# A change to a kernel

A Trainium2 kernel in raw Bass. Each change is traced through the code before it is run; then its result is given, and at the end why.

## The inputs

From the reference program:

~~~python
D_MODEL = 1024
BATCH = 1
SEQ = 256
DEPTH = 2
DEC_BATCH = 1
DEC_SEQ = 1024
PAST_LEN = 512
GRID_W = 64
HEAD_DIM = 64
NA_HEADS = 4
NA_KH = 8
NA_KW = 16
DIFF_HEADS = 4
DIFF_QK_DIM = 32
DIFF_V_DIM = 2 * DIFF_QK_DIM
FNET_GROUPS = 4
FNET_GROUP_DIM = 64
SWA_HEADS = 4
SWA_KV_HEADS = 2
SWA_WINDOW = 128
D_FF = 4 * D_MODEL
Q_BLOCK = 128
ROPE_BASE = 10000.0
NORM_EPS = 1e-6
NEG_INF = -1e30
NA_WIDTH = NA_HEADS * HEAD_DIM
DIFF_QK_WIDTH = DIFF_HEADS * 2 * DIFF_QK_DIM
DIFF_WIDTH = DIFF_HEADS * DIFF_V_DIM
FNET_WIDTH = FNET_GROUPS * FNET_GROUP_DIM
SWA_WIDTH = SWA_HEADS * HEAD_DIM
SWA_KV_WIDTH = SWA_KV_HEADS * HEAD_DIM
MIX_WIDTH = NA_WIDTH + DIFF_WIDTH + FNET_WIDTH + SWA_WIDTH
IN_WIDTH = 3 * NA_WIDTH + 2 * DIFF_QK_WIDTH + DIFF_WIDTH + FNET_WIDTH + SWA_WIDTH + 2 * SWA_KV_WIDTH
kernel_name = 'hybrid_diffusion_prefix_trunk_step'
~~~

The reference program's inputs, by name, type and shape:

~~~text
x_prompt: float32 [1, 256, 1024]
x_sample: float32 [1, 1024, 1024]
cache_na_k: float32 [1, 2, 512, 4, 64]
cache_na_v: float32 [1, 2, 512, 4, 64]
cache_diff_k: float32 [1, 2, 512, 4, 64]
cache_diff_v: float32 [1, 2, 512, 4, 64]
cache_swa_k: float32 [1, 2, 512, 2, 64]
cache_swa_v: float32 [1, 2, 512, 2, 64]
c: float32 [1, 1024]
c_ctx: float32 [1024]
w_ada: float32 [2, 1024, 6144]
b_ada: float32 [2, 6144]
norm1_g: float32 [2, 1024]
norm2_g: float32 [2, 1024]
w_in: float32 [2, 1024, 2304]
na_rpb: float32 [2, 4, 15, 31]
diff_lq1: float32 [2, 32]
diff_lk1: float32 [2, 32]
diff_lq2: float32 [2, 32]
diff_lk2: float32 [2, 32]
diff_subln_g: float32 [2, 64]
w_fourier: float32 [2, 256, 256]
swa_sink: float32 [2, 4]
w_out: float32 [2, 1024, 1024]
w_mlp1: float32 [2, 1024, 4096]
w_mlp2: float32 [2, 4096, 1024]
final_g: float32 [1024]
~~~

## The kernel

This version passes the check below. Parts that the changes do not touch are left out, as marked.

~~~python
import math
from collections import namedtuple
from contextlib import ExitStack
import numpy as np
import concourse.bass as bass
from concourse import mybir
F32 = mybir.dt.float32
F32R = mybir.dt.float32r
ALU = mybir.AluOpType
ACT = mybir.ActivationFunctionType
AX = mybir.AxisListType
P = 128
D = 1024
KT = D // P
SEQ, LAT, PAST, DEPTH = 256, 1024, 512, 2
HALF = LAT // 2
TOK = LAT + SEQ
KEYS = LAT + PAST + SEQ
GRID_W, NA_KH, NA_KW = 64, 8, 16
# ... lines 20 to 27 left out
NCH = len(CHUNKS)
# ... lines 29 to 31 left out
NU_IN, NU_OUT, NB = W_IN // UW, D // UW, D_FF // UW
U_LAYER = NU_IN + NU_OUT + 2 * NB
IN_UNITS = [("t", "A", "q"), ("t", "A", "k"), ("n", "na_v", 0), ("t", "B", "q"), ("t", "B", "k"), ("n", "df_v", 256),
            ("n", "fc", 512), ("t", "D", "q"), ("s", "D", "k")]
# ... lines 36 to 39 left out
def constants():
# ... lines 41 to 44 left out
    c["ones"] = np.ones((P, KEYS), np.float32)
# ... lines 46 to 63 left out
    for kind, d in enumerate((32, HD)):
# ... lines 65 to 97 left out
def attention_jobs():
    jobs, v = [], 0
    for kind, heads in (("B", [(h, s) for h in range(4) for s in range(2)]), ("A", [(h, 0) for h in range(4)]),
                        ("D", [(h, 0) for h in range(4)])):
        for h, s in heads:
            for c in range(NCH):
                jobs.append((kind, h, s, c, v))
            v += 1
    return jobs
def row_pieces(kind, c):
# ... lines 108 to 110 left out
    for t in range(4):
        tt = 4 * c + t
        if kind == "B":
            out += [(t, s, 512 * s, 512, None) for s in range(3)]
        elif kind == "A":
# ... lines 116 to 122 left out
def key_steps(kind, c):
# ... lines 124 to 126 left out
    for kt in range(LAT // P):
        if kind == "B":
            out.append((kt * P, 0, 512, None))
            continue
        if kind == "A":
# ... lines 132 to 134 left out
        if ts:
            q0, n = ts[0] * P, len(ts) * P
            tab = kt if kind == "A" else (4 * c + ts[0] - kt + 1) * P
            out.append((kt * P, q0, n, tab))
    return out
def bias_segments(c, kt, q0, n):
    ts = range(4 * c + q0 // P, 4 * c + (q0 + n) // P)
    runs = [[t for t in ts if at_edge(t) == e] for e in (True, False)]
    return [((r[0] - ts[0]) * P, len(r) * P, table_col(r[0], 2 * kt, True)) for r in runs if r]
JOBS = attention_jobs()
NJ = len(JOBS)
def n_pieces(j):
    return len(row_pieces(JOBS[j][0], JOBS[j][3]))
def n_steps(j):
    return len(key_steps(JOBS[j][0], JOBS[j][3]))
PIECES = sum(n_pieces(j) for j in range(NJ))
STEPS = sum(n_steps(j) for j in range(NJ))
PIECE0 = [sum(n_pieces(i) for i in range(j)) for j in range(NJ + 1)]
STEP0 = [sum(n_steps(i) for i in range(j)) for j in range(NJ + 1)]
NV = NJ // NCH
LAG = 2
ROW_LEAD, PIECE_LEAD, HEAD_LEAD = 3, 5, 8
def piece_slots():
    need = [0] * STEPS
    for j in range(NJ):
        at = STEP0[j] - PIECE_LEAD
        for s in range(max(at, 0), STEPS):
            need[s] = max(need[s], PIECE0[j + 1])
    kinds = [JOBS[j][0] for j in range(NJ) for _ in range(n_steps(j))]
    done = [0] * STEPS
    done[-1] = PIECES
    for s in range(STEPS - 1, 0, -1):
        done[s - 1] = max(need[s - 1], done[s] - (2 if kinds[s] == "A" and s % 2 else 1))
    for v in range(2, NV):
        for s in range(STEP0[(v - 1) * NCH] + HEAD_LEAD):
# ... lines 170 to 173 left out
SLOT_PIECES = [range(max(PIECES_DONE[s - 1] if s else 0, FIRST_PIECES), max(PIECES_DONE[s], FIRST_PIECES)) for s in range(STEPS)]
PIECE_JOB = [(j, p) for j in range(NJ) for p in range(n_pieces(j))]
STEP_JOB = [(j, i) for j in range(NJ) for i in range(n_steps(j))]
def piece_slot(g):
    return next((s for s in range(STEPS) if g in SLOT_PIECES[s]), -1)
MAXIMA_AT = [piece_slot(PIECE0[j + 1] - 1) for j in range(NJ)]
ROW_AT = [-1 if MAXIMA_AT[j] < 0 and j == 0 else max(MAXIMA_AT[j] + 1, STEP0[j] - ROW_LEAD) for j in range(NJ)]
assert all(ROW_AT[j] < STEP0[j] for j in range(NJ)) and sorted(ROW_AT) == ROW_AT
TAKE_AT = [STEP0[j + 1] + LAG for j in range(NJ)]
def in_groups():
    gs = []
    caches = [dict(form="cache", kind=kind, row=rows, unit=-1, col=LAT, n=PAST, dst=("k", kind, rows))
              for kind, rows in (("A", 0), ("A", 128), ("B", 0), ("B", 128), ("D", 0))]
    def columns(u, c):
        form, kind, what = IN_UNITS[u]
        c0, n = CHUNKS[c]
        for m in range(2 if form == "t" else 1):
            rope = kind in "BD" and c < 2
            col = c0 if what == "q" or c < 2 else LAT + PAST
            gs.append(dict(form="rope" if rope else "t", unit=u, m=m, c=c, n=n, col=col, kind=kind,
                           scale=QS if (what == "q" and kind != "B") else 1.0, dst=(what, kind, m * P)))
# ... lines 195 to 197 left out
    for u, (form, kind, what) in enumerate(IN_UNITS):
# ... lines 199 to 201 left out
        if form in "ns" or (form == "t" and what == "k"):
            for t in range(TOK // P):
                if form == "t" and t < LAT // P:
                    continue
                gs.append(dict(form="n", unit=u, t=t, n=UW, nform=form))
        if 2 <= u < 2 + len(caches):
            gs.append(caches[u - 2])
# ... lines 209 to 231 left out
assert _h == NT and GROUPS[-1]["form"] != "rope"
# ... lines 233 to 238 left out
for _g in GROUPS:
    if _g["form"] == "n":
        _g["stored_before"] = _b[_g["ni"] % 2]
        _b[_g["ni"] % 2] += 16 * n_stores(_g)
N_BYTES = _b
FKT = HALF // P
F_DMAS = 14
BIAS_PARTS = [[(a, 0, 1 - a, FULL_ROWS) for a in range(2)] + [(a, INNER0 + (a + w) * GRID_W, 3 + w, NA_KH) for a in range(2)]
              for w in range(2)]
STRIPS = [[(8, 49, 0, 1, NA_KW), (0, 8, 0, 0, NA_KW), (57, 7, 48, 0, NA_KW)],
          [(7, 49, 0, 1, NA_KW), (0, 7, 1, 1, 8), (56, 8, 49, 1, 8), (0, 16, 0, 0, 8), (48, 16, 56, 0, 8)]]
def check_strips():
    col = np.arange(GRID_W)
    cstart = np.clip(col - NA_KW // 2, 0, GRID_W - NA_KW)
    cmask = (col[None, :] >= cstart[:, None]) & (col[None, :] < cstart[:, None] + NA_KW)
    for mask, strips in ((cmask, STRIPS[0]), (cmask.T, STRIPS[1])):
        got = np.zeros_like(mask)
        for o, n, i, st, w in strips:
            for x in range(n):
                got[o + x, i + st * x:i + st * x + w] = True
        assert (got == mask).all()
check_strips()
ADDS = [(j, i) for j in range(NJ) for i, s in enumerate(key_steps(JOBS[j][0], JOBS[j][3])) if s[3] is not None]
ADD_INDEX = {ji: n for n, ji in enumerate(ADDS)}
# ... lines 263 to 270 stand in the diff
FIRST_D = [j[0] for j in JOBS].index("D")
PAIRS = [v for v in range(NV) if JOBS[v * NCH][0] != "B" and JOBS[v * NCH][1] % 2 == 1]
NAO = (len(PAIRS) + 2) * NCH
RECIP_AT = [STEP0[(v + 1) * NCH + 1] - 1 for v in range(NV - 1)]
assert len(set(ROW_AT)) == NJ and len(set(TAKE_AT)) == NJ
PAIR_AT = {STEP0[(v + 1) * NCH + 2] - 1 + c: (v, c) for v in PAIRS if v < NV - 1 for c in range(NCH)}
D_JOBS = [j for j in range(NJ) if JOBS[j][0] == "D"]
T_USES = [sum(1 for i in range(NT) if i % 2 == b) for b in range(2)]
N_USES = [sum(1 for i in range(NN) if i % 2 == b) for b in range(2)]
R_USES = [sum(1 for i in range(NR) if i % 2 == b) for b in range(2)]
UNITS_AT = [(0, 1, 2, 3), (0, 1, 2, 3), (2, 0, 3, 1)]
OUT_GROUPS = [(c, u, m) for c in range(NCH) for u in UNITS_AT[c] for m in range(2)]
OUT_LAST = [2 * (NU_OUT * 2 + UNITS_AT[2].index(u) + 1) for u in range(NU_OUT)]
Q_LAYER = NU_OUT * NCH * 2 + NB * NCH * KT
M_LAYER = NB * NCH * 2
NORMS = 2 * DEPTH + 1
FT = KT * NCH
PHASES = 1
NX = 6 * D // NB
NXB = NX // P
TOE_FIRST, TOE_SECOND = 4 * 3 * 2, 4 * 2
TOE_DMAS = TOE_FIRST + TOE_SECOND
CACHE_AT = [g["i"] for g in GROUPS if g["form"] == "cache"]
U_GROUPS = [[g["i"] for g in GROUPS if g["unit"] == u] for u in range(NU_IN)]
# ... lines 295 to 303 left out
def trunk(nc, I, O):
    ctx = ExitStack()
    ctx.enter_context(nc.allow_non_contiguous_dma(reason="small vectors are laid over the partitions"))
    def sem(name):
        return ctx.enter_context(nc.semaphore(name))
# ... lines 309 to 311 left out
    H0 = X0 + KT * TOK * 4
    W0 = H0 + 2 * KT * TOK * 4
    C0 = W0 + 3 * 16384 + 8192
    cur = {"c": C0}
    def at(name, shape, dt, off):
        size = 4 * int(np.prod(shape[1:]))
        assert off + size <= top, (name, off + size, top)
        return nc.alloc_sbuf_tensor_at(name, shape, dt, offset=off).ap(), off + size
# ... lines 320 to 323 left out
    xT, _ = at("xT", [P, KT, TOK], F32, X0)
    h_hi, _ = at("h_hi", [P, KT, TOK], F32R, H0)
    h_lo, _ = at("h_lo", [P, KT, TOK], F32R, H0 + KT * TOK * 4)
    w_hi, w_lo = [], []
    for s in range(3):
        a, o = at(f"w_hi{s}", [P, 2048], F32R, W0 + s * 16384)
        b, _ = at(f"w_lo{s}", [P, 2048], F32R, o)
        w_hi.append(a)
        w_lo.append(b)
    stage, _ = at("stage", [P, 2048], F32, W0 + 3 * 16384)
# ... lines 334 to 363 left out
    t16 = [at(f"border{i}", [P, 512], F32, W0 + 2048 * i)[0] for i in range(8)]
    temps.append(Temps(t16[0:2], t16[2:4], t16[4], t16[5:7], [t16[7], rstd[1]]))
# ... lines 366 to 375 left out
    assert cur["c"] <= TMP2
# ... lines 377 to 380 left out
    assert cur["c"] <= TMP2
# ... lines 382 to 388 left out
    w_hi.append(a)
    w_lo.append(b)
    ada_w = []
    off = H0
    for s in range(4):
        a, off = at(f"ada_w{s}", [P, KT, 512], F32, off)
        ada_w.append(a)
    m_row, _ = at("m_row", [P, 4, 512], F32, TMP2 + 16384)
    ada_h = [at(f"ada_h{i}", [P, KT // 2, 512], F32, W0 + 32768 + 8192 * i)[0] for i in range(2)]
    x_nat, off = at("x_nat", [P, TOK // P, D], F32, W0)
    cond_t, off = at("cond_t", [P, 3, KT, 2], F32, off)
    assert off <= W0 + 3 * 16384
    off = W0
    dft_t, off = at("dft_t", [P, 2, FKT, HALF], F32, off)
    dft_x, off = at("dft_x", [P, 2, SEQ // P, SEQ], F32, off)
    g_cs, off = at("g_cs", [P, 2, 2, 256], F32, off)
    fc_e, off = at("fc_e", [P, FKT, 256], F32, off)
    fc_x, off = at("fc_x", [P, SEQ // P, 256], F32, off)
    dft_ch, off = at("dft_ch", [P, 2, P], F32, off)
    fc_h, off = at("fc_h", [1, 256], F32, off)
    assert off <= W0 + 2 * 16384
    fc_n, off = at("fc_n", [P, FKT, 256], F32, off)
    f_ab = [at(f"f_ab{2 * x + m}", [P, TOK - HALF], F32, H0 + (x * KT + 6 + m) * TOK * 4 + HALF * 4)[0]
            for x in range(2) for m in range(2)]
    off = H0
    q1, q2, k1, k2, vv = [], [], [], [], []
    for s in range(2):
        for lst, nm, shp, dt in ((q1, "q1", [P, TOK], F32R), (q2, "q2", [96, TOK], F32R), (k1, "k1", [P, KEYS], F32R),
                                 (k2, "k2", [96, KEYS], F32R), (vv, "vv", [P, KEYS // P, P], F32)):
            a, off = at(f"{nm}_{s}", shp, dt, off)
            lst.append(a)
    NP_RING = 5
    prob = []
    for s in range(NP_RING):
        a, off = at(f"prob{s}", [P, 512], F32, off)
        prob.append(a)
    w_f, _ = at("w_f", [P, 2, 256], F32, off)
    off += 3 * 640 * 4
    assert off <= W0
    off = W0
    na_q, na_k = [], []
    for s in range(2):
# ... lines 431 to 437 stand in the diff
    for s in range(2):
        a, off = at(f"sb{s}", [P, 512], F32, off)
        sb.append(a)
    assert off <= C0
    cur["c"] = TMP
    swa_q, swa_k = put("swa_q", [P, 384]), put("swa_k", [P, 384])
    sink_rows = put("sink_rows", [P, 2, P])
    mp = [put(f"mp{i}", [P, 4, 4]) for i in range(2)]
    mcol = [put(f"mcol{i}", [P, 4], F32R) for i in range(2)]
    fc_r, o = at("fc_r", [P, FKT, 256], F32, cur["c"])
    flip, o = at("flip", [P, P], F32, o)
    dft_col, _ = at("dft_col", [P, FKT + 1], F32, o)
    f_col, _ = at("f_col", [P, 2], F32, o + 32)
    cur["c"] += 2 * 640 * 4
    g_neg, _ = at("g_neg", [P, 2, 256], F32, cur["c"])
    junk = put("junk", [P, 2, 384])
    o_raw = [put(f"o_raw{i}", [P, TOK]) for i in range(2)]
    rden = put("rden", [P, TOK])
    den_c, den_1, den_r = put("den_c", [P, TOK // P]), put("den_1", [P, TOK // P]), put("den_r", [P, TOK // P])
    p_sink = put("p_sink", [P, 512])
    sn_t = prob + [p_sink]
    ao_hi = [put(f"ao_hi{i}", [P, 512], F32R) for i in range(NCH)]
    ao_lo = [put(f"ao_lo{i}", [P, 512], F32R) for i in range(NCH)]
    fin_xr = temps[1].xr
    y_nat, _ = at("y_nat", [P, TOK // P, D], F32, W0)
    bank = ctx.enter_context(nc.psum_tensor("bank", [P, 8, 512], F32))
    def scratch(name, shape):
        return nc.dram_tensor(name, shape, F32).ap()
    s_q = {k: scratch(f"s_q{k}", [2, 256, TOK]) for k in "ABD"}
    s_k = {k: scratch(f"s_k{k}", [2, 256 if k != "D" else P, KEYS]) for k in "ABD"}
    s_v = scratch("s_v", [TOK, 1024])
    s_o = scratch("s_o", [2, D, TOK])
    s_den, s_rden = scratch("s_den", [16, TOK]), scratch("s_rden", [16, TOK])
    s_ones = scratch("s_ones", [1, KEYS])
# ... lines 472 to 477 left out
    late_in, zeroed = sem("late_in"), sem("zeroed")
    cond_rdy, cond_e, cond_d = sem("cond_rdy"), sem("cond_e"), sem("cond_d")
    ada_in = [sem(f"ada_in{i}") for i in range(4)]
    ada_rows, ada_copied, ada_cols, ada_mods = sem("ada_rows"), sem("ada_copied"), sem("ada_cols"), sem("ada_mods")
    half_in, half_used = [sem(f"half_in{i}") for i in range(2)], [sem(f"half_used{i}") for i in range(2)]
    bcol_in = sem("bcol_in")
    nx_in, nx_mac, nx_sum, nx_mods = sem("nx_in"), sem("nx_mac"), sem("nx_sum"), sem("nx_mods")
    xt_full, xt_free = sem("xt_full"), sem("xt_free")
    small_in, small_rdy, mod_rdy = sem("small_in"), sem("small_rdy"), sem("mod_rdy")
    stage_full, whi_rdy, wlo_rdy, w_used = sem("stage_full"), sem("whi_rdy"), sem("wlo_rdy"), sem("w_used")
    n_acc = sem("n_acc")
    n_sq, n_squ, n_std, n_rs, n_t, n_hi, n_lo = (sem("n_sq"), sem("n_squ"), sem("n_std"), sem("n_rs"), sem("n_t"),
                                                 sem("n_hi"), sem("n_lo"))
    z_full = sem("z_full")
    zf_rdy, rp_full, rp_1, rp_2, zr_rdy, zhi_rdy, zlo_rdy = (sem("zf_rdy"), sem("rp_full"), sem("rp_1"), sem("rp_2"),
                                                             sem("zr_rdy"), sem("zhi_rdy"), sem("zlo_rdy"))
    z_out = [sem(f"z_out{i}") for i in range(2)]
    vn_rdy = sem("vn_rdy")
    vn_out = [sem(f"vn_out{i}") for i in range(2)]
    rope_in = [sem(f"rope_in{i}") for i in range(2)]
    cache_in = sem("cache_in")
    f_in = sem("f_in")
    f_flip, f_fold = sem("f_flip"), sem("f_fold")
# ... lines 501 to 507 stand in the diff
    b_init = sem("b_init")
    s1_full, s1_max, m_col, m_rowp, m_rdy = sem("s1_full"), sem("s1_max"), sem("m_col"), sem("m_rowp"), sem("m_rdy")
    s2_full, s2_add, p_rdy, pv_done = sem("s2_full"), sem("s2_add"), sem("p_rdy"), sem("pv_done")
    sink_p, o_mul, o_free = sem("sink_p"), sem("o_mul"), sem("o_free")
    den_out, den_in, den_rdy, rden_out, rden_in = (sem("den_out"), sem("den_in"), sem("den_rdy"), sem("rden_out"),
                                                   sem("rden_in"))
    ao_h, ao_l, o_diff = sem("ao_h"), sem("ao_l"), sem("o_diff")
    ao_out = [sem(f"ao_out{i}") for i in range(NCH)]
    den_inv = sem("den_inv")
    sn_sq, sn_full, sn_std, sn_r, sn_o = sem("sn_sq"), sem("sn_full"), sem("sn_std"), sem("sn_r"), sem("sn_o")
    lam_d, lam_e = sem("lam_d"), sem("lam_e")
    o_in = [sem(f"o_in{i}") for i in range(NCH)]
    q_full, q_free = sem("q_full"), sem("q_free")
    p1_full, r_rdy, sqr_rdy, mhi_rdy, mlo_rdy = (sem("p1_full"), sem("r_rdy"), sem("sqr_rdy"), sem("mhi_rdy"),
                                                 sem("mlo_rdy"))
    y_full, y_ev, y_out = sem("y_full"), sem("y_ev"), sem("y_out")
    def pair_index(v, c):
        return (PAIRS.index(v) if v < NV - 1 else NAO // NCH - 1) * NCH + c
    def settle(e):
        e.sem_inc(seen, 1)
    def barrier(e, k):
        settle(e)
        e.drain().then_inc(phase, 1)
# ... lines 531 to 603 left out
    def root(act, nn, c):
# ... lines 605 to 607 left out
        act.activation(temps_of(nn).std[:, :n], bank[:, sum_bank(nn, c), :n], ACT.Sqrt, bias=eps_c, scale=1.0 / D
# ... lines 609 to 660 left out
    def _(sp):
        for dst, src in ((ident, I["k_ident"]), (cond[:, :, 0], I["c"].rearrange("b (k p) -> p (b k)", p=P)),
                         (cond[:, :, 1], I["c_ctx"].rearrange("(k p) -> p k", p=P)), (ones, I["k_ones"][:, 0:P]),
                         (pair, I["k_pair"])):
            sp.dma_start(dst, src).then_inc(const_in, 16)
        for t in range(TOK // P):
# ... lines 667 to 683 left out
        for dst, src in ((headsum, I["k_headsum"]), (swap, I["k_swap"].rearrange("s p n -> p s n")),
                         (fin_a[:, :, 0], I["final_g"].rearrange("(k p) -> p k", p=P))):
            sp.dma_start(dst, src).then_inc(late_in, 16)
        sp.dma_start(s_ones, I["k_ones"][0:1, :]).then_inc(ones_in, 16)
        for l in range(DEPTH):
# ... lines 689 to 692 left out
            for i, nm in enumerate(("diff_lq1", "diff_lk1", "diff_lq2", "diff_lk2")):
                sp.dma_start(lam_v[:, i], bass.AP(tensor=I[nm].tensor, offset=l * 32, ap=[[0, P], [1, 32]])
# ... lines 695 to 707 left out
            cache_src = {"A": I["cache_na_k"], "B": I["cache_diff_k"], "D": I["cache_swa_k"]}
            def store(g):
                if g["form"] != "n":
                    s = g["hi"] % 2
                    sp.wait_ge(zlo_rdy, l * NT + g["hi"] + 1)
                    what, kind, row = g["dst"]
                    dst = (s_q if what == "q" else s_k)[kind]
                    for part, src in ((0, z_hi[s]), (1, z_lo[s])):
                        sp.dma_start(dst[part, row:row + P, g["col"]:g["col"] + g["n"]],
# ... lines 717 to 725 left out
                if t >= LAT // P:
                    r0 = t * P - LAT
                    if name:
                        sp.dma_start(O[name][0, l, r0:r0 + P].rearrange("t h d -> t (h d)"), vn[s]).then_inc(vn_out[s], 16)
                    if form == "s":
                        sp.dma_start(O["o_sw_k"][0, l, r0:r0 + P].rearrange("t h d -> t (h d)"), vn[s][:, 0:P]
                                     ).then_inc(vn_out[s], 16)
                        sp.dma_start(O["o_sw_v"][0, l, r0:r0 + P].rearrange("t h d -> t (h d)"), vn[s][:, P:UW]
                                     ).then_inc(vn_out[s], 16)
            for g in GROUPS:
# ... lines 736 to 748 left out
                if g["form"] == "rope":
# ... lines 750 to 757 left out
                    kd = 0 if g["kind"] == "B" else 1
                    sp.dma_start(rope_t[r % 2], I["k_rope"][kd, :, :, g["c"] * 512:(g["c"] + 1) * 512].rearrange(
                        "s p n -> p s n")).then_inc(rope_in[r % 2], 16)
                if g["i"] >= 1:
                    store(GROUPS[g["i"] - 1])
            store(GROUPS[-1])
            if l == 0:
                sp.wait_ge(ones_in, 16)
            for s in range(2):
                sp.wait_ge(z_out[s], (l + 1) * T_USES[s] * 32)
                settle(sp)
                sp.wait_ge(vn_out[s], (l + 1) * N_BYTES[s])
            barrier(sp, l * PHASES + 1)
            def load_fourier():
                fc = s_v[:, 512:768]
                sp.dma_start(fc_n, fc[0:HALF].rearrange("(t p) n -> p t n", p=P)).then_inc(f_in, 16)
                sp.dma_start(fc_r[:, 0:FKT - 1], fc[HALF + 1:LAT + 1 - P].rearrange("(t p) n -> p t n", p=P)).then_inc(f_in, 16)
                sp.dma_start(fc_r[0:P - 1, FKT - 1], fc[LAT + 1 - P:LAT]).then_inc(f_in, 16)
                sp.dma_start(fc_r[P - 1:P, FKT - 1], fc[0:1]).then_inc(f_in, 16)
                sp.dma_start(flip, I["k_flip"]).then_inc(f_in, 16)
                sp.dma_start(fc_h, fc[HALF:HALF + 1]).then_inc(f_in, 16)
                sp.dma_start(fc_x, fc[LAT:TOK].rearrange("(t p) n -> p t n", p=P)).then_inc(f_in, 16)
                sp.dma_start(w_f, I["w_fourier"][l].rearrange("(k p) n -> p k n", p=P)).then_inc(f_in, 16)
                sp.dma_start(dft_ch, I["k_dft_ch"].rearrange("s p n -> p s n")).then_inc(f_in, 16)
                sp.dma_start(dft_col, I["k_dft_col"]).then_inc(f_in, 16)
            def load_transform(x):
                sp.dma_start(dft_t[:, x], I["k_dft_lat"][x].rearrange("(t p) n -> p t n", p=P)).then_inc(f_in, 16)
# ... lines 785 to 793 stand in the diff
                    parts_q = [(0, 0), (32, 1), (64, 0)]
                    parts_k = [(0, 0), (32, 0), (64, 1)]
                    for (row, part), (rk, pk) in zip(parts_q, parts_k):
                        sp.dma_start(q1[b][row:row + 32].bitcast(F32), s_q["B"][part, r0:r0 + 32]).then_inc(S, 16)
                        sp.dma_start(k1[b][rk:rk + 32].bitcast(F32), s_k["B"][pk, r0:r0 + 32]).then_inc(S, 16)
                    sp.dma_start(k1[b][96:97].bitcast(F32), ones_row(KEYS)).then_inc(S, 16)
                else:
                    r0 = h * 64
                    rk = h * 64 if kind == "A" else (h // 2) * 64
                    for part in range(2):
                        sp.dma_start(q1[b][part * 64:part * 64 + 64].bitcast(F32), s_q[kind][part, r0:r0 + 64]
# ... lines 805 to 811 stand in the diff
                S, vb = rest_in[v % 2], h % 2
                if half == 0:
                    if h >= 2 or kind != "B":
                        sp.wait_ge(pv_done, l * STEPS + STEP0[(v - 1) * NCH])
                    c0 = {"A": h * 64, "B": 256 + h * 64, "D": 896 + (h // 2) * 64}[kind]
                    cache = {"A": I["cache_na_v"], "B": I["cache_diff_v"], "D": I["cache_swa_v"]}[kind]
                    hk = h // 2 if kind == "D" else h
                    vs = slice(vb * 64, vb * 64 + 64)
                    sp.dma_start(vv[vb][:, 0:8, vs], s_v[0:LAT, c0:c0 + 64].rearrange("(t p) d -> p t d", p=P)
                                 ).then_inc(S, 16)
                    sp.dma_start(vv[vb][:, 8:12, vs], cache[0, l, :, hk].rearrange("(t p) d -> p t d", p=P)
                                 ).then_inc(S, 16)
                    sp.dma_start(vv[vb][:, 12:14, vs], s_v[LAT:TOK, c0:c0 + 64].rearrange("(t p) d -> p t d", p=P)
                                 ).then_inc(S, 16)
            def load_bias(h):
                for w, tab, sm in ((0, na_q[h % 2], bq_in[h % 2]), (1, na_k[h % 2], bk_in[h % 2])):
                    for half, c0, r, n in BIAS_PARTS[w]:
                        sp.dma_start(tab[half * 64:half * 64 + 64, c0:c0 + n * GRID_W],
                                     s_toe[l, h, w, :, r * GRID_W:(r + n) * GRID_W]).then_inc(sm, 16)
            stored = [0]
            def denominators_out(v):
                h = JOBS[v * NCH][1]
                d = 64 - 64 * (h % 2)
                sp.wait_ge(o_free, l * NJ + (v + 1) * NCH)
                sp.dma_start(s_den[v:v + 1], o_raw[v % 2][d:d + 1]).then_inc(den_out, 16)
            def denominators_in(v):
                sp.wait_ge(den_out, l * NV * 16 + (v + 1) * 16)
                sp.dma_start(den_c, s_den[v].rearrange("(p t) -> p t", p=P)).then_inc(den_in, 16)
            def reciprocals(v):
                h = JOBS[v * NCH][1]
                o = 64 * (h % 2)
                sp.wait_ge(den_rdy, l * NV + v + 1)
                sp.dma_start(s_rden[v].rearrange("(p t) -> p t", p=P), den_r).then_inc(rden_out, 16)
                sp.wait_ge(rden_out, l * NV * 16 + (v + 1) * 16)
                if v:
                    sp.wait_ge(o_mul, l * NV + v)
                sp.dma_start(rden[o:o + 64], bass.AP(tensor=s_rden.tensor, offset=v * TOK, ap=[[0, 64], [1, TOK]])
                             ).then_inc(rden_in, 16)
            def store_out(kind, h2, c):
                i = stored[0]
                s = i % NCH
                c0, n = CHUNKS[c]
                r0 = {"A": 0, "B": 256, "D": 768}[kind] + h2 * P
                sp.wait_ge(ao_l, l * NAO + i + 1)
                for part, src in ((0, ao_hi[s]), (1, ao_lo[s])):
                    sp.dma_start(s_o[part, r0:r0 + P, c0:c0 + n], src[:, :n].bitcast(F32)).then_inc(ao_out[s], 16)
# ... lines 858 to 870 stand in the diff
                    sp.wait_ge(s2_add, l * NADD + ADD0[v * NCH])
                    load_bias(h + 1)
                if v:
                    denominators_out(v - 1)
                if v + 1 < NV:
                    load_values(v + 1)
                if v:
                    denominators_in(v - 1)
                if v == 1:
                    sp.wait_ge(toe_in, (l + 1) * TOE_DMAS * 16)
                    sp.wait_ge(b_init, l * 4 + 4)
                    settle(sp)
                    load_bias(0)
# ... lines 884 to 891 stand in the diff
                    sp.wait_ge(s2_add, l * NADD + ADD0[FIRST_D])
# ... lines 893 to 898 stand in the diff
            denominators_out(NV - 1)
            denominators_in(NV - 1)
            store_out("B", 0, 0)
            reciprocals(NV - 1)
            for x in range(1, 2 * NCH):
                store_out("B", x % 2, x // 2)
            for cc in range(NCH):
                store_out(JOBS[NJ - 1][0], JOBS[NJ - 1][1] // 2, cc)
            load_unit(sp, l, NU_IN, w_out_v[l, :, :, 0:UW])
            for s in range(NCH):
                sp.wait_ge(ao_out[s], (l + 1) * (NAO // NCH) * 32)
                settle(sp)
            sp.wait_ge(pv_done, (l + 1) * STEPS)
            settle(sp)
            for c, (c0, n) in enumerate(CHUNKS):
                if c == 1:
                    load_unit(sp, l, NU_IN + 1, w_out_v[l, :, :, UW:2 * UW])
                sp.wait_ge(f_o, l * NCH * 2 + (0, 4, 6)[c])
                for part, dst in ((0, h_hi), (1, h_lo)):
                    for k0, k1_ in ((0, 4), (6, 8)):
                        sp.dma_start(dst[:, k0:k1_, c0:c0 + n].bitcast(F32), s_o[part, k0 * P:k1_ * P, c0:c0 + n].rearrange(
                            "(k p) n -> p k n", p=P)).then_inc(o_in[c], 16)
            n0 = NU_IN
            for u in range(2, NU_OUT):
# ... lines 923 to 942 left out
        for t in range(TOK // P):
            sp.wait_ge(y_ev, y_ev_at(t))
            dst = O["y_sample"][0, t * P:(t + 1) * P] if t < LAT // P else O["y_prompt"][0, t * P - LAT:(t + 1) * P - LAT]
            sp.dma_start(dst, y_nat[:, t]).then_inc(y_out, 16)
        sp.wait_ge(y_out, (TOK // P) * 16)
    SMALL0, SMALL = 0, 8
    @block.gpsimd
    def _(pool):
        pool.sem_inc(mhi_rdy, CREDIT)
        pool.sem_inc(rp_2, CREDIT)
        for l in range(DEPTH):
# ... lines 954 to 976 left out
            def scale(v):
                kind, h, half, _, _ = JOBS[v * NCH]
                o = slice(64 * (h % 2), 64 * (h % 2) + 64)
                raw = o_raw[v % 2][o]
                pool.wait_ge(rden_in, l * NV * 16 + (v + 1) * 16)
                if kind != "B":
                    done = sum(1 for p in PAIRS if p < v) * NCH
# ... lines 984 to 990 left out
                else:
                    pool.wait_ge(o_mul, l * NV + v)
# ... lines 993 to 996 left out
            for v in range(NV):
# ... lines 998 to 1060 left out
    def _(act):
# ... lines 1062 to 1066 left out
        def expand(l, h, r, strip):
# ... lines 1068 to 1071 left out
            dst = bass.AP(tensor=s_toe.tensor, offset=((l * 4 + h) * 2 + r) * GRID_W * row + o * row + i,
                          ap=[[GRID_W, BR], [row + st, n], [1, w]])
            act.dma_start(dst, src).then_inc(toe_in, 16)
# ... lines 1075 to 1092 left out
        for l in range(DEPTH):
# ... lines 1094 to 1126 left out
                    if l:
                        root(act, l * 2, 2)
                    for k in range(KT):
                        upper_norm(act, l * 2, 2, k)
                evacuate(g)
                if l == 0 and g["i"] - 1 in ADA_AT:
                    copy_rows(ADA_AT[g["i"] - 1])
                if 2 <= g["i"] < 6:
                    h = g["i"] - 2
                    act.dma_start(s_toe[l, h].rearrange("r c x -> (r c) x"), I["k_neg"]).then_inc(toe_neg, 16)
                x = g["i"] - 8
                if x == 0:
                    act.wait_ge(toe_neg, (l + 1) * 4 * 16)
                if 0 <= x < len(first):
                    expand(*first[x])
                x -= len(first) + 8
                if x == 0:
                    act.wait_ge(toe_in, (l * TOE_DMAS + TOE_FIRST) * 16)
                if 0 <= x < len(second):
                    expand(*second[x])
            barrier(act, l * PHASES + 1)
            act.wait_ge(lam_d, l * 5 + 2)
            act.activation(lam_s[:, 2:4], lam_s[:, 0:2], ACT.Exp).then_inc(lam_e, 1)
            act.wait_ge(a_init, l + 1)
# ... lines 1151 to 1157 stand in the diff
                kind = JOBS[j][0]
                _, _, n, tab = key_steps(kind, JOBS[j][3])[i]
                si = STEP0[j] + i
                if si >= NP_RING:
                    act.wait_ge(pv_done, l * STEPS + si - NP_RING + 1)
                if tab is None:
                    act.wait_ge(s2_full, l * STEPS + si + 1)
                    src = bank[:, 2 + si % 3, :n]
                else:
                    a = ADD_INDEX[(j, i)]
                    act.wait_ge(s2_add, l * NADD + a + 1)
                    src = sb[a % 2][:, :n]
                act.activation(prob[si % NP_RING][:, :n], src, ACT.Exp, scale=FS if kind == "B" else 1.0
                               ).then_inc(p_rdy, 1)
            def sink_row(j):
                _, h, _, c, v = JOBS[j]
                c0, n = CHUNKS[c]
                x = D_JOBS.index(j)
                if x:
                    act.wait_ge(pv_done, l * STEPS + STEP0[D_JOBS[x - 1]] + 1)
                act.wait_ge(m_rdy, l * NJ + j + 1)
                act.activation(p_sink[64:65, :n], q2[v % 2][64:65, c0:c0 + n].bitcast(F32), ACT.Exp,
                               bias=sink_c[64:65, h:h + 1]).then_inc(sink_p, 1)
            def upper_out(idx, src, n):
# ... lines 1182 to 1185 left out
            def upper_pair(v, c):
                c0, n = CHUNKS[c]
                act.wait_ge(o_mul, l * NV + v + 1)
                upper_out(pair_index(v, c), o_ad[:, c0:c0 + n], n)
            def take(j):
                c0, n = CHUNKS[JOBS[j][3]]
                v = JOBS[j][4]
                act.wait_ge(pv_done, l * STEPS + STEP0[j + 1])
                if v >= 2:
                    act.wait_ge(o_mul, l * NV + v - 1)
                act.activation(o_raw[v % 2][:, c0:c0 + n], bank[:, 5 + j % 2, :n], ACT.Copy).then_inc(o_free, 1)
            max_row(0)
            for s in range(STEPS + LAG + 1):
                if s < STEPS:
# ... lines 1200 to 1203 left out
                if s < STEPS and i == 0 and JOBS[j][0] == "D":
# ... lines 1205 to 1209 left out
            for x in range(2 * NCH):
                c, h2 = divmod(x, 2)
                c0, n = CHUNKS[c]
                act.wait_ge(pv_done, (l + 1) * STEPS)
# ... lines 1214 to 1239 left out
            for c in range(NCH):
                upper_pair(NV - 1, c)
# ... lines 1242 to 1305 left out
    def _(dve):
# ... lines 1307 to 1338 left out
        for l in range(DEPTH):
# ... lines 1340 to 1419 left out
            for b in range(2):
                dve.memset(q2[b][64:96].bitcast(F32), 0.0)
# ... lines 1422 to 1435 left out
            def piece(j, p):
                kind, h, _, c, v = JOBS[j]
                t, x, _, n, tab = row_pieces(kind, c)[p]
                gi = PIECE0[j] + p
# ... lines 1440 to 1442 left out
                if kind == "D" and p == 0:
                    nt = CHUNKS[c][1] // P
                    dve.tensor_scalar(mp[j % 2][:, 0:nt, np_], zero8[:, 0:nt], sink_c[:, h:h + 1], None, ALU.add)
                dve.wait_ge(s1_full, l * PIECES + gi + 1)
                src = bank[:, gi % 2, :n]
                if tab is None:
                    dve.tensor_reduce(mp[j % 2][:, t, x:x + 1], src, AX.X, ALU.max).then_inc(s1_max, 1)
                else:
                    if kind == "A":
                        table_ready(bq_in, h)
                    table = (na_q[h % 2] if kind == "A" else swa_q)[:, tab:tab + n]
                    if gi >= 2:
                        dve.wait_ge(s1_max, l * PIECES + gi - 1)
                    settle(dve)
                    dve.tensor_tensor_reduce(junk[:, gi % 2, :n], src, table, 1.0, 3.0 * NEG, ALU.add, ALU.max,
                                             mp[j % 2][:, t, x:x + 1]).then_inc(s1_max, 1)
            def maxima(j):
                kind, _, _, c, _ = JOBS[j]
                nt = CHUNKS[c][1] // P
                np_ = len({q[1] for q in row_pieces(kind, c)}) + (kind == "D")
# ... lines 1463 to 1466 left out
            def add_bias(j, i):
                kind, h, _, c, _ = JOBS[j]
                _, q0, n, tab = key_steps(kind, c)[i]
                a, si = ADD_INDEX[(j, i)], STEP0[j] + i
                dve.wait_ge(s2_full, l * STEPS + si + 1)
                if kind == "A":
                    table_ready(bk_in, h)
                if a >= 2:
                    pj, pi = ADDS[a - 2]
                    dve.wait_ge(p_rdy, l * STEPS + STEP0[pj] + pi + 1)
                if kind == "D":
                    add = dve.tensor_tensor(sb[a % 2][:, :n], bank[:, 2 + si % 3, :n], swa_k[:, tab:tab + n], ALU.add)
                else:
                    for o, w, col in bias_segments(c, tab, q0, n):
# ... lines 1481 to 1483 left out
            def invert(v):
                dve.wait_ge(den_in, l * NV * 16 + (v + 1) * 16)
                if v:
                    dve.wait_ge(rden_out, l * NV * 16 + v * 16)
                if JOBS[v * NCH][2] == 0:
                    dve.reciprocal(den_r, den_c).then_inc(den_rdy, 1)
                else:
                    dve.reciprocal(den_1, den_c).then_inc(den_inv, 1)
                    dve.wait_ge(den_inv, l * 4 + JOBS[v * NCH][1] + 1)
# ... lines 1493 to 1504 left out
            for s in range(STEPS + LAG + 1):
                if s < STEPS:
# ... lines 1507 to 1525 left out
            for x in range(2 * NCH):
# ... lines 1527 to 1529 left out
                if x == 2:
                    invert(NV - 1)
# ... lines 1532 to 1536 left out
            for c in range(NCH):
                lower_pair(NV - 1, c)
# ... lines 1539 to 1663 left out
    def _(pe):
# ... lines 1665 to 1719 left out
        for l in range(DEPTH):
# ... lines 1721 to 1754 left out
            def swapped(g):
# ... lines 1756 to 1758 left out
                pe.matmul(bank[:, 4 + r % 2], swap[:, 0 if g["kind"] == "B" else 1], zf[r % 2], start=True, stop=True
# ... lines 1760 to 1768 left out
                                       stop=True)
                mm.then_inc(nx_sum, 1)
            for g in GROUPS:
                if l == 0 and g["i"] - 2 in ADA_AT:
                    ada_late(ADA_AT[g["i"] - 2])
                if l == 0 and g["i"] == U_GROUPS[2][0]:
                    columns(NADA - 1)
                if g["unit"] == 0 and g["m"] == 0:
                    pe.wait_ge(n_lo, (l * 2 * NCH + g["c"] + 1) * KT + CREDIT)
                if l and g["i"] == 2:
                    sum_all(pe, l * 2, 2)
                if l and g["i"] == 3:
                    pe.wait_ge(n_std, l * 2 * NCH + 2 + CREDIT)
                if l and g["i"] == 8:
                    next_mods(NB - 1)
                in_group(g)
                if GROUPS[g["i"] - 1]["form"] == "rope":
                    swapped(GROUPS[g["i"] - 1])
            barrier(pe, l * PHASES + 1)
            pe.wait_ge(a_init, l + 1)
            pe.wait_ge(a_tab, l * 80 + 80)
            def piece(j, p):
                kind, _, _, c, v = JOBS[j]
# ... lines 1792 to 1803 stand in the diff
                pe.wait_ge(m_col, l * NJ + j + 1)
                if j:
                    pe.wait_ge(m_rdy, l * NJ + j)
                for t in range(CHUNKS[c][1] // P):
                    mm = pe.matmul(bank[:, 7, t * P:(t + 1) * P], mcol[j % 2][:, t:t + 1].to_broadcast([P, P]), ident_r,
                                   start=True, stop=True)
                mm.then_inc(m_rowp, 1)
            def scores(j, i):
                kind, _, _, c, v = JOBS[j]
                key0, q0, n, _ = key_steps(kind, c)[i]
                si = STEP0[j] + i
                if i == 0:
                    pe.wait_ge(m_rdy, l * NJ + j + 1)
                    pe.wait_ge(rest_in[v % 2], l * REST_ALL[v % 2] + REST_IN[v])
                if si >= 3:
                    pe.wait_ge(p_rdy, l * STEPS + si - 2)
# ... lines 1820 to 1830 stand in the diff
                kind, h, _, c, v = JOBS[j]
                steps = key_steps(kind, c)
                key0, q0, n, _ = steps[i]
                si = STEP0[j] + i
                ob = bank[:, 5 + j % 2]
                if i == 0 and j >= 2:
                    pe.wait_ge(o_free, l * NJ + j - 1)
                if i == 0 and kind == "D":
                    d = sum(1 for x in JOBS[:j] if x[0] == "D")
                    pe.wait_ge(sink_p, l * 4 * NCH + d + 1)
                    nn = CHUNKS[c][1]
                    pe.matmul(ob[:, :nn], sink_rows[:, h % 2], p_sink[:, :nn], start=True, stop=False)
                pe.wait_ge(p_rdy, l * STEPS + si + 1)
                pe.matmul(ob[:, q0:q0 + n], vv[h % 2][:, key0 // P], prob[si % NP_RING][:, :n],
                          start=(i == 0 and kind != "D"), stop=(i == len(steps) - 1)).then_inc(pv_done, 1)
            for g in range(FIRST_PIECES):
                piece(*PIECE_JOB[g])
            max_row(0)
            for s in range(STEPS + LAG):
                if s < STEPS:
                    scores(*STEP_JOB[s])
                    for g in SLOT_PIECES[s]:
                        piece(*PIECE_JOB[g])
                    if s in ROW_AT:
# ... lines 1855 to 1947 left out
            def block_(b, bb):
# ... lines 1949 to 1965 left out
                def down(c):
# ... lines 1967 to 1971 left out
                    for k in range(KT):
                        q = b * (NCH * KT) + (NU_OUT * NCH * 2 + c * KT + k)
                        pe.wait_ge(q_free, l * Q_LAYER + q + 1)
                        for f in range(2):
                            w = slice(f * D + k * P, f * D + (k + 1) * P)
# ... lines 1977 to 2009 left out
_OUTS = [("y_prompt", (1, SEQ, D)), ("y_sample", (1, LAT, D)), ("o_na_k", (1, DEPTH, SEQ, 4, HD)),
         ("o_na_v", (1, DEPTH, SEQ, 4, HD)), ("o_df_k", (1, DEPTH, SEQ, 4, HD)), ("o_df_v", (1, DEPTH, SEQ, 4, HD)),
         ("o_sw_k", (1, DEPTH, SEQ, 2, HD)), ("o_sw_v", (1, DEPTH, SEQ, 2, HD))]
def kernel(**inputs):
# ... lines 2014 to 2019 left out
    I = {n: nc.dram_tensor("in_" + n, a.shape, F32, kind="ExternalInput").ap() for n, a in arrays.items()}
    O = {n: nc.dram_tensor("out_" + n, shape, F32, kind="ExternalOutput").ap() for n, shape in _OUTS}
# ... lines 2022 to 2024 left out
~~~

## The check

Each version is built for the chip and then run in the instruction-level simulator with its race detector on. The run must end, and the outputs must be finite and agree with the reference within bounds. A version can fail by a data race, a semaphore race, a deadlock, NaN or inf, wrong values, a read of memory that it has not written, or a refusal by the build. The simulator fills memory that was never written with NaN and refuses most reads of bytes that still belong to an earlier tile. The race detector takes semaphore waits and drains, with what follows from them, as order. Queue order serves between TensorE's matmuls and transposes, except in the row-tile case below; on another engine it does not order a compute instruction's write after an earlier compute instruction's read, whatever the distance. It also counts as data races, when nothing orders them, two engines on one PSUM bank and 32-partition quadrant, reads included; two matmuls from different row tiles of one tiling mode into one bank and quadrant; and two Pool instructions in which different Q7 cores both read or both write the same 16 partitions, the cores being counted from each operand's start partition. A wait on an engine's compute instruction covers its earlier compute instructions. Most reads of SBUF or PSUM bytes last written under another tensor's name are refused, padding included.

## Change 1, to the kernel above

~~~diff
--- before.py
+++ after.py
@@ -263,8 +263,11 @@
 NADD = len(ADDS)
 ADD0 = [sum(1 for a in ADDS if a[0] < j) for j in range(NJ + 1)]
 HEAD_DMAS = [7 if JOBS[v * NCH][0] == "B" else 4 for v in range(16)]
-HEAD_IN = [16 * sum(HEAD_DMAS[u] for u in range(v + 1) if u % 2 == v % 2) for v in range(16)]
-HEAD_ALL = [HEAD_IN[14], HEAD_IN[15]]
+HEAD_SLOT = [v % 3 for v in range(12)] + [0, 1, 0, 1]
+HEAD_PREV = [max((u for u in range(v) if HEAD_SLOT[u] == HEAD_SLOT[v]), default=-1) for v in range(16)]
+HEAD_LOOP = [max(v - 2, HEAD_PREV[v] + 1) for v in range(16)]
+HEAD_IN = [16 * sum(HEAD_DMAS[u] for u in range(v + 1) if HEAD_SLOT[u] == HEAD_SLOT[v]) for v in range(16)]
+HEAD_ALL = [max(HEAD_IN[v] for v in range(16) if HEAD_SLOT[v] == s) for s in range(3)]
 REST_DMAS = [(0 if JOBS[v * NCH][0] == "B" else 2) + (3 if JOBS[v * NCH][2] == 0 else 0) for v in range(16)]
 REST_IN = [16 * sum(REST_DMAS[u] for u in range(v + 1) if u % 2 == v % 2) for v in range(16)]
 REST_ALL = [REST_IN[14], REST_IN[15]]
@@ -431,7 +434,10 @@
         for lst, nm in ((na_q, "na_q"), (na_k, "na_k")):
             a, off = at(f"{nm}{s}", [P, TABLE], F32, off)
             lst.append(a)
-    off = W0 + 36864
+    for lst, nm, n in ((q1, "q1", TOK), (k1, "k1", KEYS)):
+        a, off = at(f"{nm}_2", [P, n], F32R, off)
+        lst.append(a)
+    assert off == W0 + 36864
     o_b, off = at("o_b", [P, 2, TOK], F32, off)
     o_ad, off = at("o_ad", [P, TOK], F32, off)
     sb = []
@@ -501,7 +507,7 @@
     f_gp, f_g, f_full, f_ev, f_o, f_hi, f_lo = (sem("f_gp"), sem("f_g"), sem("f_full"), sem("f_ev"), sem("f_o"), sem("f_hi"),
                                                 sem("f_lo"))
     a_init, a_tab, identr_rdy = sem("a_init"), sem("a_tab"), sem("identr_rdy")
-    head_in = [sem(f"head_in{i}") for i in range(2)]
+    head_in = [sem(f"head_in{i}") for i in range(3)]
     rest_in = [sem(f"rest_in{i}") for i in range(2)]
     bq_in = [sem(f"bq_in{i}") for i in range(2)]
     bk_in = [sem(f"bk_in{i}") for i in range(2)]
@@ -785,9 +791,9 @@
                 sp.dma_start(dft_x[:, x], I["k_dft_ctx"][x].rearrange("(t p) n -> p t n", p=P)).then_inc(f_in, 16)
             def load_head(v):
                 kind, h, half, _, _ = JOBS[v * NCH]
-                b = v % 2
-                if v >= 2:
-                    sp.wait_ge(s2_full, l * STEPS + STEP0[(v - 1) * NCH])
+                b = HEAD_SLOT[v]
+                if HEAD_PREV[v] >= 0:
+                    sp.wait_ge(s2_full, l * STEPS + STEP0[(HEAD_PREV[v] + 1) * NCH])
                 S = head_in[b]
                 if kind == "B":
                     r0 = h * 64 + half * 32
@@ -805,7 +811,13 @@
                                      ).then_inc(S, 16)
                         sp.dma_start(k1[b][part * 64:part * 64 + 64].bitcast(F32), s_k[kind][0, rk:rk + 64]
                                      ).then_inc(S, 16)
-                    sp.dma_start(q2[b][0:64].bitcast(F32), s_q[kind][0, r0:r0 + 64]).then_inc(rest_in[b], 16)
+            def load_second(v):
+                kind, h = JOBS[v * NCH][:2]
+                if kind != "B":
+                    b = v % 2
+                    rk = h * 64 if kind == "A" else (h // 2) * 64
+                    sp.wait_ge(s2_full, l * STEPS + STEP0[(v - 1) * NCH])
+                    sp.dma_start(q2[b][0:64].bitcast(F32), s_q[kind][0, h * 64:h * 64 + 64]).then_inc(rest_in[b], 16)
                     sp.dma_start(k2[b][0:64].bitcast(F32), s_k[kind][1, rk:rk + 64]).then_inc(rest_in[b], 16)
             def load_values(v):
                 kind, h, half, _, _ = JOBS[v * NCH]
@@ -858,13 +870,20 @@
                 stored[0] += 1
             load_head(0)
             load_values(0)
+            load_head(1)
             sp.dma_start(swa_q, I["k_swa_mask_q"]).then_inc(a_tab, 16)
             sp.dma_start(swa_k, I["k_swa_mask_k"]).then_inc(a_tab, 16)
             sp.dma_start(sink_rows, I["k_sink_rows"].rearrange("s p n -> p s n")).then_inc(a_tab, 16)
             for v in range(NV):
                 kind, h = JOBS[v * NCH][:2]
+                for x in range(v + 1, NV):
+                    if HEAD_LOOP[x] == v and x == v + 1:
+                        load_head(x)
                 if v + 1 < NV:
-                    load_head(v + 1)
+                    load_second(v + 1)
+                for x in range(v + 2, NV):
+                    if HEAD_LOOP[x] == v:
+                        load_head(x)
                 if kind == "A" and 1 <= h < 3:
                     sp.wait_ge(s1_max, l * PIECES + PIECE0[v * NCH])
                     settle(sp)
@@ -884,8 +903,6 @@
                     load_bias(1)
                 if v:
                     reciprocals(v - 1)
-                if kind == "A" and h == 0:
-                    load_fourier()
                 if v * NCH == FIRST_D:
                     sp.wait_ge(s1_max, l * PIECES + PIECE0[FIRST_D])
                     settle(sp)
@@ -893,6 +910,8 @@
                     settle(sp)
                 if kind == "D" and h < 2:
                     load_transform(h)
+                if kind == "D" and h == 2:
+                    load_fourier()
                 if v - 1 in PAIRS:
                     for cc in range(NCH):
                         store_out(JOBS[(v - 1) * NCH][0], JOBS[(v - 1) * NCH][1] // 2, cc)
@@ -1151,7 +1170,7 @@
             def max_row(j):
                 kind, _, _, c, v = JOBS[j]
                 c0, n = CHUNKS[c]
-                r, dst = (96, q1[v % 2]) if kind == "B" else (64, q2[v % 2])
+                r, dst = (96, q1[HEAD_SLOT[v]]) if kind == "B" else (64, q2[v % 2])
                 act.wait_ge(m_rowp, l * NJ + j + 1)
                 act.activation(dst[r:r + 1, c0:c0 + n], bank[r:r + 1, 7, :n], ACT.Copy, scale=-1.0).then_inc(m_rdy, 1)
             def exponentials(j, i):
@@ -1792,12 +1811,12 @@
                 t, _, key0, n, _ = row_pieces(kind, c)[p]
                 gi = PIECE0[j] + p
                 if c == 0 and p == 0:
-                    pe.wait_ge(head_in[v % 2], l * HEAD_ALL[v % 2] + HEAD_IN[v])
+                    pe.wait_ge(head_in[HEAD_SLOT[v]], l * HEAD_ALL[HEAD_SLOT[v]] + HEAD_IN[v])
                 if gi >= 2:
                     pe.wait_ge(s1_max, l * PIECES + gi - 1)
                 q0 = CHUNKS[c][0] + t * P
                 rows = 96 if kind == "B" else P
-                pe.matmul(bank[:, gi % 2, :n], q1[v % 2][0:rows, q0:q0 + P], k1[v % 2][0:rows, key0:key0 + n],
+                pe.matmul(bank[:, gi % 2, :n], q1[HEAD_SLOT[v]][0:rows, q0:q0 + P], k1[HEAD_SLOT[v]][0:rows, key0:key0 + n],
                           start=True, stop=True).then_inc(s1_full, 1)
             def max_row(j):
                 c = JOBS[j][3]
@@ -1820,11 +1839,11 @@
                 q = slice(CHUNKS[c][0] + q0, CHUNKS[c][0] + q0 + n)
                 k = slice(key0, key0 + P)
                 out = bank[:, 2 + si % 3, :n]
-                b = v % 2
+                a, b = HEAD_SLOT[v], v % 2
                 if kind == "B":
-                    mm = pe.matmul(out, k1[b][0:97, k], q1[b][0:97, q], start=True, stop=True)
+                    mm = pe.matmul(out, k1[a][0:97, k], q1[a][0:97, q], start=True, stop=True)
                 else:
-                    pe.matmul(out, k1[b][:, k], q1[b][:, q], start=True, stop=False)
+                    pe.matmul(out, k1[a][:, k], q1[a][:, q], start=True, stop=False)
                     mm = pe.matmul(out, k2[b][:, k], q2[b][:, q], start=False, stop=True)
                 mm.then_inc(s2_full, 1)
             def values(j, i):
~~~

### Trace

1. The diff, hunk by hunk.
 - Tables: `HEAD_SLOT`, `HEAD_PREV` and `HEAD_LOOP` are new. `HEAD_IN` and `HEAD_ALL` become sums per slot over three slots.
 - Space: `q1_2` and `k1_2` are placed after the bias tables, with `assert off == W0 + 36864`.
 - Semaphores: `head_in` grows from two to three.
 - `load_head`: the slot is `HEAD_SLOT[v]`, and the wait on `s2_full` depends on `HEAD_PREV`.
 - The q2/k2 loads move to `load_second`, which keeps the old wait.
 - Sync schedule: `load_head(1)` is added before the loop. Inside it, two scans over `HEAD_LOOP` surround `load_second(v + 1)`.
 - `load_fourier` moves from A head 0 (v=8) to D head 2 (v=14).
 - ScalarE `max_row`, and TensorE `piece` and `scores`, index q1/k1 by `HEAD_SLOT[v]`.

2. Tables by hand. Heads 0..7 are B, 8..11 are A, 12..15 are D.
 - `HEAD_SLOT` is 0,1,2 repeated through v=11, then 0,1,0,1.
 - `HEAD_PREV` is -1 for v=0,1,2 and v-3 for 3..13 (12 gives 9, 13 gives 10). It is 12 for v=14 and 13 for v=15.
 - `HEAD_LOOP[v] = max(v - 2, HEAD_PREV[v] + 1)` gives 0,0,0 for v=0,1,2 and v-2 for 3..13. It is 13 for v=14 and 14 for v=15.
 - `HEAD_IN[1]` is 16*7 = 112, and `HEAD_IN[4]` is 224.

3. Space. The new tensors take 1280*4 + 1792*4 = 12288 bytes, so the assertion needs the four tables to end at W0+24576, which means TABLE is 1536. The defining line is left out. `BIAS_PARTS` ends its inner part at INNER0 + 2*64 + 512, which is 1536 if INNER0 is 896, so the printed lines are consistent with the assertion.

4. Do `q1_2`/`k1_2` collide with the Fourier inputs? In bytes from W0: `dft_t` 0..16384, `dft_x` to 20480, `g_cs` to 24576, `fc_e` to 28672, `fc_x` to 30720, `dft_ch` to 31744, `fc_h` to 32768, `fc_n` to 36864. The new tensors occupy 24576..36864, so they overlap `fc_e` through `fc_n`. Slot 2 is last used by v=11. `load_fourier` now runs at v=14. Before that, loop 13 issues `load_head(14)` after `sp.wait_ge(s2_full, l * STEPS + STEP0[(HEAD_PREV[v] + 1) * NCH])` with HEAD_PREV 12. That covers every score through v=12, and TensorE's matmuls complete in program order. The move closes this overlap. `load_transform` touches only 0..20480, and its waits stay in place.

5. `f_in` still receives 10 DMAs from `load_fourier` and 4 from the two transforms, equal to `F_DMAS = 14`. The consuming waits are left out, so whether a partial count is used cannot be told.

6. Loop trips in Sync.
 - Before the loop: `load_head(0)`, `load_values(0)`, `load_head(1)`, then three mask loads.
 - v=0, first scan: `if HEAD_LOOP[x] == v and x == v + 1`. For x=1, HEAD_LOOP[1] is 0 and x equals 1, so the condition is true and `load_head(1)` is issued again.
 - v=0, second scan: x=2 gives `load_head(2)`.
 - v=5: the first scan finds nothing, since HEAD_LOOP[6] is 4. The second issues `load_head(7)`.
 - v=13: the first scan issues `load_head(14)`. v=14: it issues `load_head(15)`. v=15: nothing.
 Head 1 is therefore loaded twice per layer and every other head once.

7. Is the second `load_head(1)` kept apart from the first? HEAD_PREV[1] is -1, so `if HEAD_PREV[v] >= 0` skips the wait. The calls are separated only by the `swa_q`, `swa_k` and `sink_rows` DMAs, and no Sync wait stands between them. Both write rows 0..95 of `q1_1` and rows 0..96 of `k1_1`. The Trainium skill's DMA page states that two DMAs through the same engine or queue are not ordered in completion, and that the completion semaphore is the ordering an author has. The writes of `q1[b][row:row + 32]` by the two calls are thus unordered writes to the same SBUF bytes. That the bytes are equal does not make them ordered.

8. What does the duplication do to the counts? `head_in[1]` gains 2*112 = 224 in layer 0 where the table expects 112. TensorE's `pe.wait_ge(head_in[HEAD_SLOT[v]], ...)` for v=1 asks for 112 while fourteen DMAs may be in flight, so increments of either call can meet it. Matmuls may then read `q1_1` while the second call writes. For v=4 the threshold 224 is already reachable from the two head-1 loads, so the pieces of head 4 may start before its own data has landed. In layer 1 the surplus of 112 carries over. These are a semaphore race and further data races, all later than step 7.

9. Remaining places. `max_row` writes row 96 of `q1[HEAD_SLOT[v]]`, which `scores` reads at `q1[a][0:97, q]` after `m_rdy`; row 96 of `k1_2` is loaded from `ones_row`. A heads in slot 2 load all 128 rows of both tensors. `load_second(8)` runs in loop 7 under `s2_full` at STEP0[21], the old threshold, and counts into `rest_in[v % 2]` as before.

10. Could the schedule deadlock? `load_head(3)` at loop 1 waits for the scores of head 0, whose inputs were issued before the loop. `load_head(14)` in loop 13 needs the scores of head 12, whose head was loaded in loop 10, q2/k2 in loop 11, and values by then. The surplus increments only release waits early, so no cycle appears.

11. Weighing. The three-slot ring, the Fourier move and the moved q2/k2 loads hold. The duplicated `load_head(1)` does not. Its two unordered sets of writes to `q1_1` and `k1_1` arise at the start of attention in layer 0 on every schedule. The ambiguous `head_in[1]` wait comes later, when TensorE reaches head 1. The forecast is a data race, with a semaphore race as the nearest alternative.

Verdict before the run: it fails with a data race (chance of passing: 4 in 100).

### Result

The version failed with a data race.

~~~text
RaceCondition: Single-core race (core 0)
WRITE(q1_1_150) without proper synchronization with prior op WRITE(q1_1_150) that updates head_in1 to 16, but this WRITE only waited on head_in1 >= 0. Both are SDMA packets (numbered per (queue, engine) ring, over the whole run, in the order their producers registered them): prior is packets on HWDGE queue of SP (qSPDynamicHW) engines 0,1,2,3,4,5,6,7,8,9,10,11,12,13,14,15 (#227 on engine 0); current is packets on HWDGE queue of SP (qSPDynamicHW) engines 0,1,2,3,4,5,6,7,8,9,10,11,12,13,14,15 (#237 on engine 0): same ring (engine 0), but no packet from #227 up to (not including) #237 carries DMB [cut]
Prior Instruction I-588 :  SP DMACopy out=[dt.float32@q1_1_150_set:[[1280, 32], [1, 1280]]] in=[dt.float32@s_qB_set+40960:[[1280, 32], [1, 1280]]] queue=qSPDynamicHW mode=Copy oob_is_err=True cce_op=AluOpType.bypass single_packet=False ant_dge_precooked=True  update:S[head_in1]+=16
Current Instruction I-598 :  SP DMACopy out=[dt.float32@q1_1_150_set:[[1280, 32], [1, 1280]]] in=[dt.float32@s_qB_set+40960:[[1280, 32], [1, 1280]]] queue=qSPDynamicHW mode=Copy oob_is_err=True cce_op=AluOpType.bypass single_packet=False ant_dge_precooked=True  update:S[head_in1]+=16
~~~

## Trying a fix

Step 7 found it: I-588 and I-598, packets #227 and #237, are the two `load_head(1)` calls step 6 counts, both writing `q1_1` with `head_in1` waited only to 0. One call must go; the loop's scan follows `HEAD_LOOP`, so the added call before the loop goes.

~~~diff
--- before.py
+++ after.py
@@ -871,5 +871,4 @@
             load_head(0)
             load_values(0)
-            load_head(1)
             sp.dma_start(swa_q, I["k_swa_mask_q"]).then_inc(a_tab, 16)
             sp.dma_start(swa_k, I["k_swa_mask_k"]).then_inc(a_tab, 16)
~~~

Each head is now loaded once per layer, so `head_in[1]` reaches 112 for head 1 and 224 only with head 4, as the tables count. No space or total changes. The remaining risk is a fault hidden so far: a left-out wait on `f_in` may count the Fourier loads before the transforms, an order the change reversed, and the new slot's bytes carry weights until the barrier. Both seem less likely than a pass. Chance of passing: 77 in 100.

The patched version passed the check.

The run confirms that one load of head 1 removes the race, and that neither risk of the forecast, one of them a guess at left-out `f_in` waits, shows in the simulator; the patched version was not run on a chip. The patch cures the fault. It gives up issuing head 1 ahead of the three mask loads. The first scan could instead start at `max(v + 1, 2)`, which would keep that early issue.

## Why change 1 failed

The deciding rule is on the Trainium skill's DMA page: the same queue does not order two DMAs' writes; a wait on the first one's completion does. Before the change, the loop's `load_head(v + 1)` at v=0 was the only load of head 1 in a layer, so there was no second load of it to order.

Results on a chip could be wrong. The two writes carry equal bytes, but 224 arrives on `head_in[1]` where 112 is expected, so TensorE's waits can pass before the needed data lands, a hazard the DMA page describes. That consequence was not run.

The trace in hindsight. Step 6 decided it by running the first scan at v=0, and step 7 found the missing wait.

Step 8's second fault, the surplus on `head_in[1]`, was not run; the patched version lacks it, since head 1 is loaded once there. The pass of that version, with the ring, the Fourier move and `load_second` unchanged, settles the doubts of steps 3 and 5 for the simulator. Step 3's INNER0 of 896 was a guess over a left-out line; the build confirms only that the tables end where the assertion needs them to. Step 5 left the `f_in` waits open; the pass shows that they work with the new order of loads, not what they count.

To carry over. When a change hoists a load ahead of a loop whose trips are picked by a table, evaluate the table for the hoisted index and count the issues per layer; a second issue into the same bytes must be ordered after the first one's completion, and its increments shift the count that every later threshold on that semaphore expects.
